# A change to a kernel

A Trainium2 kernel in raw Bass. Each change is traced through the code before it is run; then its result is given, and at the end why.

## The inputs

From the reference program:

~~~python
D_MODEL = 1024
BATCH = 1
SEQ = 128
DEPTH = 2
DEC_BATCH = 1
DEC_SEQ = 256
PAST_LEN = 128
GRID_W = 64
N_BRANCH = 4
BRANCH_W = D_MODEL // 4
HEAD_DIM = 64
Q_BLOCK = 128
NA_HEADS = BRANCH_W // HEAD_DIM
NA_WIN_R = 8
NA_WIN_C = 16
SWA_HEADS = BRANCH_W // HEAD_DIM
SWA_KV_HEADS = SWA_HEADS // 2
SWA_WINDOW = 128
SWA_BLOCK = 128
HY_WIDTH = BRANCH_W
HY_ORDER = 2
HY_FREQS = 16
HY_EMB = 1 + 2 * HY_FREQS
HY_HIDDEN = 64
HY_MIN_DECAY = 3.07
HY_MAX_DECAY = 15.35
DIFF_HD = 32
DIFF_HEADS = BRANCH_W // (2 * DIFF_HD)
D_FF = 128 * ((8 * D_MODEL // 3 + 127) // 128)
ROPE_BASE = 10000.0
EPS = 1e-6
NEG = -1e30
N_MOD = 9
NA_W = 3 * NA_HEADS * HEAD_DIM
SWA_QW = SWA_HEADS * HEAD_DIM
SWA_KVW = SWA_KV_HEADS * HEAD_DIM
SWA_W = SWA_QW + 2 * SWA_KVW
HY_IN_W = 3 * HY_WIDTH
DIFF_W = 3 * DIFF_HEADS * 2 * DIFF_HD
GATE_W = N_BRANCH * D_MODEL
SPLIT_IDX = (NA_W, NA_W + SWA_W, NA_W + SWA_W + HY_IN_W, NA_W + SWA_W + HY_IN_W + DIFF_W)
IN_W = SPLIT_IDX[-1] + GATE_W
~~~

The reference program's inputs, by name, type and shape:

~~~text
x_prompt: float32 [1, 128, 1024]
x_sample: float32 [1, 256, 1024]
cache_na_k: float32 [1, 2, 4, 128, 64]
cache_na_v: float32 [1, 2, 4, 128, 64]
cache_swa_k: float32 [1, 2, 2, 128, 64]
cache_swa_v: float32 [1, 2, 2, 128, 64]
cache_diff_k: float32 [1, 2, 4, 128, 64]
cache_diff_v: float32 [1, 2, 4, 128, 64]
c: float32 [1, 1024]
c_ctx: float32 [1024]
w_ada: float32 [2, 1024, 9216]
b_ada: float32 [2, 9216]
norm_ffn1: float32 [2, 1024]
norm_mix: float32 [2, 1024]
norm_ffn2: float32 [2, 1024]
final_norm: float32 [1024]
ffn1_w1: float32 [2, 1024, 2816]
ffn1_w3: float32 [2, 1024, 2816]
ffn1_w2: float32 [2, 2816, 1024]
ffn2_w1: float32 [2, 1024, 2816]
ffn2_w3: float32 [2, 1024, 2816]
ffn2_w2: float32 [2, 2816, 1024]
w_in: float32 [2, 1024, 6912]
w_branch: float32 [2, 4, 256, 1024]
w_out: float32 [2, 1024, 1024]
na_rpb: float32 [2, 4, 15, 31]
swa_sink: float32 [2, 4]
hy_short_w: float32 [2, 3, 768]
hy_short_b: float32 [2, 768]
hy_w1: float32 [2, 33, 64]
hy_b1: float32 [2, 64]
hy_w2: float32 [2, 64, 64]
hy_b2: float32 [2, 64]
hy_w3: float32 [2, 64, 1024]
hy_sin_freq: float32 [2, 64]
hy_log_decay: float32 [2, 1024]
hy_skip: float32 [2, 2, 256]
diff_lambda: float32 [2, 4, 32]
diff_subln: float32 [2, 64]
~~~

## The kernel

This version passes the check below. Parts that the changes do not touch are left out, as marked.

~~~python
import math
from contextlib import ExitStack
import numpy as np
import concourse.bass as bass
from concourse import mybir
F32 = mybir.dt.float32
F32R = mybir.dt.float32r
ALU = mybir.AluOpType
ACT = mybir.ActivationFunctionType
AX_X = mybir.AxisListType.X
D, T_CTX, T_DEN, DEPTH, PAST = 1024, 128, 256, 2, 128
GRID_W, WIN_R, WIN_C = 64, 8, 16
D_FF = 2816
P = 128
T = T_CTX + T_DEN
TB = T // P
C = D // P
FB = D_FF // P
N_MOD = 9
# ... lines 20 to 22 left out
GROUPS = ((0, T_CTX), (T_CTX, T))
# ... lines 24 to 30 stand in the diff
THIRDS = (8, 8, 6)
SH1, SC1, G1, SH2, SC2, G2, SH3, SC3, G3 = range(N_MOD)
N_PROJ = 22
BRANCH_ORDER = (0, 1, 3, 2)
NA, SWA, DF = range(3)
LAM_INIT = [0.8 - 0.6 * math.exp(-0.3 * l) for l in range(DEPTH)]
K_ID, K_ONES = 0, P
K_EPS = 2 * P
# ... lines 39 to 65 left out
    def __init__(self, kind, n0, tiles, l=0, which=0, hp=0, ffn=0, q=0, third=0, iters=0, first=False):
        self.kind, self.n0, self.tiles, self.l, self.which, self.hp = kind, n0, tiles, l, which, hp
        self.ffn, self.q, self.third, self.iters, self.first = ffn, q, third, iters, first
def phases():
    out, n = [], 0
    def add(kind, tiles=0, **more):
        nonlocal n
        out.append(Phase(kind, n, tiles, **more))
        n += tiles
    def feed_forward(l, ffn):
        for third, fbs in enumerate(THIRDS):
# ... lines 77 to 89 stand in the diff
ADA_FIRST = 2 * C
HEAD_PE = 7
ADA_SLOTS = 3
ADA_LAG = 3
ADA_SHARE = {(0, 0): (10, 6, 13, 6, 10, 3), (0, 1): (8, 5, 9, 5, 8, 2), (1, 0): (8, 4, 8, 4, 8, 3), (1, 1): (8, 0, 0, 0, 0, 0)}
def modulation_steps():
    at, m, groups = {}, ADA_FIRST, []
    for (l, ffn), shares in ADA_SHARE.items():
# ... lines 98 to 112 left out
def parts(tiles):
    return [(*t, part) for t in tiles for part in range(PARTS)]
def paced(tiles, side):
    out = []
    scale = len(tiles) / sum(x for x in side if not isinstance(x, tuple))
    at, done = 0.0, 0
    for x in side:
        if isinstance(x, tuple):
            out.append(x)
            continue
        at += x * scale
        upto = min(len(tiles), int(at + 0.5))
        out += tiles[done:upto]
        done = upto
    return out + tiles[done:]
# ... lines 128 to 158 left out
def staged(plan):
# ... lines 160 to 163 left out
    for s in plan:
        tile = s[0] in ("proj", "fused", "out")
# ... lines 166 to 173 left out
        if s[0] == "fused" and s[-1] == PARTS - 1:
            gates.append(("gate", *s[1:]))
            if s[1:3] == (3, C - 1):
# ... lines 177 to 183 stand in the diff
        fil += [("scale", o), 3.0]
# ... lines 185 to 192 stand in the diff
    rest = []
# ... lines 194 to 221 left out
def build(nc, w_main, w_fused, w_ada, c_rep, consts, vecs, lam, x_in, rope, bias, logdecay, kctx, vctx, mlp_w, mlp_w3, zt, dft,
          y_out, nk, nv):
    ctx = ExitStack()
    with ctx:
        def sb(name, shape, dt=F32):
            return ctx.enter_context(nc.sbuf_tensor(name, shape, dt))
# ... lines 228 to 234 stand in the diff
        vv = sb("vv", [P, V_COLS])
        mod = sb("mod", [P, N_MOD * C, 2])
        coef = sb("coef", [P, 3, C, 2])
        modb = sb("modb", [P, 2, C, 2])
        c_act = sb("c_act", [P, C, 2])
        kt = sb("kt", [P, 5, 512])
        q_swa = sb("q_swa", [P, 2, T])
        vt = sb("vt", [P, 4, 640])
        areaM, areaE, areaF = sb("areaM", [P, 3072]), sb("areaE", [P, 3072]), sb("areaF", [P, 3072])
# ... lines 244 to 249 stand in the diff
        tiny = sb("tiny", [P, 32])
        with nc.sbuf_tensor("g_hi", [P, C, T], F32R) as g_hi, nc.sbuf_tensor("g_lo", [P, C, T], F32R) as g_lo:
# ... lines 252 to 263 stand in the diff
        dft_t = areaM[:, 1536:1536 + 1280]
        na_bias = areaE[:, 0:2048].rearrange("p (b h k) -> p b h k", b=2, h=4)
        rope_t = areaE[:, 2048:3072].rearrange("p (j t) -> p j t", t=T_DEN)
        y_tok = areaE[:, 0:768].rearrange("p (k c) -> p k c", k=TB)
        spec = areaE[:, 768:2304].rearrange("p (f s c) -> p f s c", f=TB, s=2)
        spec_t = areaE[:, 2304:2816].rearrange("p (s c) -> p s c", s=2)
        sub_n, sub_o = areaE[:, 2304:2304 + T], areaE[:, 2304 + T:2304 + 2 * T]
        sq = areaF[:, :].rearrange("p (c t) -> p c t", t=T)
        sil = areaF[:, 0:2 * T].rearrange("p (s t) -> p s t", t=T)
        gf = areaF[:, 2 * T:4 * T].rearrange("p (s t) -> p s t", t=T)
        filt = areaF[:, :].rearrange("p (o f s c) -> p o f s c", o=2, f=TB, s=2)
        fw3 = areaF[0:HY_HID, 1536:2560]
        fg = areaF[0:HY_HID, 2560:2560 + T]
        rate = areaG[:, 0:1024]
        win = areaG[:, 1024:1536]
        hab = areaG[:, 1536:2048]
# ... lines 280 to 284 left out
        head_pe = [areaG[:, 1024 * i:1024 * (i + 1)] for i in range(6)]
        head_dve = [area[:, 1024 * i:1024 * (i + 1)] for area in (areaM, areaE) for i in range(3)]
        ada_raw = [areaM[:, 1024 * i:1024 * (i + 1)] for i in range(ADA_SLOTS)]
        cond_rows = areaO[:, 0:2048].rearrange("p (g k) -> p g k", g=2)
        products = areaO[:, 2048:3072]
        lam_vecs = pr[:, :, :].rearrange("p a t -> p (a t)")[:, 0:DEPTH * 128]
        ident = kk[:, K_ID:K_ID + P]
        ones = kk[:, K_ONES:K_ONES + P]
        bones = kk[:, K_BONES:K_BONES + P]
        eps = kk[:, K_EPS:K_EPS + 1]
        bank = [ctx.enter_context(nc.psum_tensor(f"bank{i}", [P, 512], F32)) for i in range(RING)]
        ps_br, ps_s, ps_t, ps_o = (ctx.enter_context(nc.psum_tensor(n, [P, 512], F32)) for n in ("ps_br", "ps_s", "ps_t", "ps_o"))
        ss, rms, inv_rms = ps_o[:, T:T + TB], tiny[:, 16:16 + TB], tiny[:, 29:29 + TB]
        vecs_in, lo_pool, xn_ready = sem("vecs_in"), sem("lo_pool"), sem("xn_ready")
        taps_h, spec_prod = sem("taps_h"), sem("spec_prod")
        consts_in, raw_in = sem("consts_in"), [sem(f"raw_in{i}") for i in range(RING)]
        hi_ready, lo_ready, tile_done, drained = sem("hi_ready"), sem("lo_ready"), sem("tile_done"), sem("drained")
        cond_act, rows_in, rows_act = sem("cond_act"), sem("rows_in"), sem("rows_act")
# ... lines 303 to 308 stand in the diff
        diag_ready, rstd_ready = sem("diag_ready"), sem("rstd_ready")
        h_ready, h_hi_ready, h_lo_ready = sem("h_ready"), sem("h_hi_ready"), sem("h_lo_ready")
        dve_order, act_order = sem("dve_order"), sem("act_order")
        lam_exp, lam_dot = sem("lam_exp"), sem("lam_dot")
# ... lines 313 to 324 left out
        merged_done, th_ready = sem("merged_done"), sem("th_ready")
        y_ready, spec_mm, spec_ready, conv_mm = sem("y_ready"), sem("spec_mm"), sem("spec_ready"), sem("conv_mm")
        out_done, kv_out, y_fin = sem("out_done"), sem("kv_out"), sem("y_fin")
        plan = mix_plan()
# ... lines 329 to 335 left out
        def out_pair(branch, blk):
            return 2 * BRANCH_ORDER.index(branch) + blk
# ... lines 338 to 344 stand in the diff
        def tile_of(step):
            return tiles[("fused" if step[0] == "gate" else step[0], *step[1:-1])]
# ... lines 347 to 350 left out
        def fcount(p):
            return FB * p.q + sum(THIRDS[:p.third])
# ... lines 353 to 360 left out
        def _(sp):
            def load(base, src, pool=None):
# ... lines 363 to 367 left out
                sp.dma_start(raw[:, slot, 0:width(base)], src).then_inc(raw_in[slot], 16)
            def load_rows(p):
                sp.wait_ge(tile_done, MIX_N0[p.l] + N_PROJ + 4 * C)
                sp.dma_start(areaO[:, 0:2048], c_rep).then_inc(rows_in, 16)
# ... lines 372 to 379 stand in the diff
            after = {}
            for p, m0, count in ADA_GROUPS:
# ... lines 382 to 419 left out
        def _(act):
            order = [0]
            def link(ins):
                order[0] += 1
                ins.then_inc(act_order, 1)
                act.wait_ge(act_order, order[0])
            def split(base, rep=0):
                if base >= N_TILES:
                    return
                slot = base % RING
                act.wait_ge(raw_in[slot], 16 * (base // RING + 1 + rep))
                if base >= RING:
                    act.wait_ge(tile_done, base - RING + 1 + 4 * rep)
                act.activation(hi[:, slot, 0:width(base)], raw[:, slot, 0:width(base)], ACT.Copy).then_inc(hi_ready, 1)
# ... lines 434 to 436 left out
            act.activation(areaO[:, 0:2048], areaO[:, 0:2048], ACT.Silu).then_inc(rows_act, 1)
            def x_square(c, drained_at):
                if drained_at is None:
                    act.wait_ge(consts_in, 32)
# ... lines 441 to 448 stand in the diff
                    for c in range(C):
                        x_square(c, None)
                    act.wait_ge(lam_dot, 1)
                    act.activation(tiny[:, 4:8], tiny[:, 0:4], ACT.Exp).then_inc(lam_exp, 1)
# ... lines 453 to 480 stand in the diff
                            act.wait_ge(drained, n0 + j - 2 + 4 * i)
                        act.activation(sil[:, s, :], bank[(n0 + j) % RING][:, 0:T], ACT.Silu).then_inc(silu_done, 1)
                peeled = int(p.first)
                for j in range(4 * peeled):
                    step(j, p.n0, fcount(p))
                    if j == 0 and p.ffn:
                        act.wait_ge(rows_in, 16 * ROWS[p.l, p.ffn])
                        act.activation(areaO[:, 0:2048], areaO[:, 0:2048], ACT.Silu).then_inc(rows_act, 1)
# ... lines 489 to 491 left out
            def down(p):
                if p.third == 2:
                    for j in range(C):
# ... lines 495 to 500 stand in the diff
                        split(p.n0 + j + AHEAD, i)
            def mix(p):
# ... lines 503 to 505 left out
                for step in plan:
                    kind = step[0]
                    if kind == "feed":
                        if tile_of(step[1:]):
# ... lines 510 to 515 stand in the diff
                        act.wait_ge(drained, at - 1)
                        act.activation(th[:, n % 2, :], bank[at % RING][:, 0:T], ACT.Tanh, scale=0.5).then_inc(th_ready, 1)
# ... lines 518 to 525 stand in the diff
                    elif kind == "taps":
# ... lines 527 to 620 left out
        def _(dve):
            order = [0]
            def link(ins):
                order[0] += 1
                ins.then_inc(dve_order, 1)
                dve.wait_ge(dve_order, order[0])
            def split(base, rep=0):
                if base >= N_TILES:
                    return
                slot = base % RING
                dve.wait_ge(hi_ready, base + 1 + 4 * rep)
                w = POOL_FROM if base in WIDE else width(base)
                dve.tensor_tensor(lo[:, slot, 0:w], raw[:, slot, 0:w], hi[:, slot, 0:w].bitcast(F32), ALU.subtract).then_inc(lo_ready, 1)
            dve.wait_ge(vecs_in, 32)
            for l in range(DEPTH):
                for i in range(2):
                    a = 128 * l + 64 * i
                    link(dve.tensor_tensor(prT[:, 0:32], lam_vecs[:, a:a + 32], lam_vecs[:, a + 32:a + 64], ALU.mult))
                    link(dve.tensor_reduce(tiny[:, 2 * l + i:2 * l + i + 1], prT[:, 0:32], AX_X, ALU.add))
            dve.memset(tiny[:, 28:29], 0.0).then_inc(lam_dot, 1)
            def lambdas():
              dve.wait_ge(lam_exp, 1)
              for l in range(DEPTH):
# ... lines 644 to 659 left out
            def scale_and_shift(p):
                modulation(p.l, (SC1, SC2, SC3)[p.which], 0)
                a = V_NORM + 3 * C * p.l + C * p.which
# ... lines 663 to 670 stand in the diff
                    dve.tensor_tensor(diag, ident.unsqueeze(1).broadcast_to([P, TB, P]), inv_rms.unsqueeze(2).broadcast_to([P, TB, P]),
                                      ALU.mult).then_inc(diag_ready, 1)
                if k == 0:
# ... lines 674 to 689 left out
                    dve.tensor_copy(mod[:, 0:HEAD_PE, :], ps_t[:, 0:2 * HEAD_PE].rearrange("p (a g) -> p a g", g=2)).then_inc(head_mod, 1)
# ... lines 691 to 697 stand in the diff
                    for c in range(C):
                        dve.scalar_tensor_tensor(h_f[:, c, :], x[:, c, :], vcol(V_FIN + c), ps_o[:, 0:T], ALU.mult, ALU.mult).then_inc(y_fin, 1)
                    return
# ... lines 701 to 723 stand in the diff
                        dve.wait_ge(tile_done, n + 1)
                        if f >= 2:
                            dve.wait_ge(g_lo_ready, f - 1)
                        dve.tensor_tensor(gf[:, j // 2 % 2, :], sil[:, j // 2 % 2, :], b, ALU.mult).then_inc(gf_ready, 1)
                        dve.tensor_tensor(g_hi[:, j // 2, :], sil[:, j // 2 % 2, :], b, ALU.mult).then_inc(drained, 2)
                    modulations(n)
            def modulations(n):
                for m in ADA_AT.get(n, ()):
                    k, slot = m - ADA_FIRST, ada_slot(m)
# ... lines 733 to 741 left out
            def add_to_x(n, c):
                dve.wait_ge(tile_done, n + 1)
                for g, (t0, t1) in enumerate(GROUPS):
# ... lines 745 to 761 stand in the diff
                if k < 4:
                    return kt[:, k - 2, 0:T], 1.0
                if k < 6:
                    return v_all[:, k - 4, :], 1.0
                if k < 8:
                    return q_swa[:, k - 6, :], 0.125
                if k == 8:
                    return kt[:, 2, 0:T], 1.0
                if k == 9:
                    return v_all[:, 2, :], 1.0
                if k < 12:
                    return q_df[:, k - 10, :], 32 ** -0.5
                if k < 14:
                    return kt[:, k - 9, 0:T], 1.0
                if k < 16:
                    return v_all[:, k - 11, :], 1.0
                return hy[:, k - 15, :], 1.0
            def mix(p):
# ... lines 780 to 782 left out
                for step in plan:
# ... lines 784 to 798 left out
                    elif kind == "gate":
# ... lines 800 to 806 left out
                        else:
                            dst = gated[:, n % 2, :]
                            if n >= 2 or i > 1:
# ... lines 810 to 822 stand in the diff
# ... lines 823 to 831 left out
                    elif kind == "taps":
# ... lines 833 to 836 left out
                        ins = dve.tensor_tensor(win, (ps_s, ps_br)[q % 2][:, :], win, ALU.mult)
# ... lines 838 to 973 left out
        def _(pool):
            def up(p):
                with pool.Fori(0, p.iters) as i:
                    for s in range(2):
                        f = fcount(p) + s
                        n = p.n0 + 2 * s + 1
                        pool.wait_ge(gf_ready, f + 1 + 2 * i)
                        pool.wait_ge(drained, n + 1 + 4 * i)
                        at = bass.ds(s + 2 * i, 1)
                        pool.tensor_tensor(g_lo[:, at, :].rearrange("p a t -> p (a t)"), gf[:, s, :],
# ... lines 984 to 995 stand in the diff
                    pool.wait_ge(tile_done, p.n0)
                    pool.dma_start(z_t, zt).then_inc(mlp_in, 16)
                    pool.dma_start(fw1, mlp_w[l, 0:HY_EMB, 0:64]).then_inc(mlp_in, 16)
# ... lines 999 to 1006 stand in the diff
                pool.wait_ge(hi_ready, base + 1)
                slot = base % RING
                pool.tensor_tensor(lo[:, slot, POOL_FROM:1280], raw[:, slot, POOL_FROM:1280],
                                   hi[:, slot, POOL_FROM:1280].bitcast(F32), ALU.subtract).then_inc(lo_pool, 1)
            def layer_loads(l):
# ... lines 1012 to 1023 left out
                    pool.wait_ge(tables_in, 16)
# ... lines 1025 to 1031 stand in the diff
                    if step[0] == "vk" and step[1] in (1, 2, 4):
                        ty = (1, 2, 4).index(step[1])
# ... lines 1034 to 1076 left out
        def _(pe):
            def ready(base, rep=0):
# ... lines 1079 to 1085 stand in the diff
                    if before is not None:
# ... lines 1087 to 1095 stand in the diff
                pe.wait_ge(head_pe_in[j % 6], 16 * (j // 6 + 1))
                for c in range(C):
# ... lines 1098 to 1104 stand in the diff
                    for b in range(TB):
# ... lines 1106 to 1113 stand in the diff
                k = nidx(p)
                if k == 0:
                    pe.wait_ge(consts_in, 32)
                    for j in range(HEAD_PE):
                        head_modulation(j)
# ... lines 1119 to 1146 stand in the diff
                    pe.wait_ge(g_lo_ready, f + c + 1)
                pe.wait_ge(silu_done, f + THIRDS[p.third])
# ... lines 1149 to 1157 left out
            def mix(p):
                l = p.l
                def have(k):
# ... lines 1161 to 1177 stand in the diff
                        def pooled(c, m=4 * C * l + C * i + n + 1):
# ... lines 1179 to 1211 left out
                    elif kind == "tapsum":
# ... lines 1213 to 1221 left out
                        last.then_inc(sum_mm, 1)
                    elif kind == "filter":
# ... lines 1224 to 1229 stand in the diff
                        for s in range(2):
                            if fc == 0:
                                last = pe.matmul(dst[:, 256 * s:256 * (s + 1)], dft_t[:, P * s:P * (s + 1)], taps[:, 0, s, :], start=True, stop=True)
# ... lines 1233 to 1357 left out
                    mix(p)
# ... lines 1359 to 1368 stand in the diff
    k[:, K_ID:K_ID + P] = np.eye(P)
# ... lines 1370 to 1419 left out
def kernel(**inp):
# ... lines 1421 to 1434 left out
    at = 0
# ... lines 1436 to 1474 left out
    bias = np.zeros((DEPTH, P, 2, 4, 256), f32)
# ... lines 1476 to 1491 left out
        bias[l] = e.reshape(4, 2, P, 256).transpose(2, 1, 0, 3)
# ... lines 1493 to 1506 left out
    ins = [nc.dram_tensor(k, w.shape, mybir.dt.from_np(w.dtype), kind="ExternalInput").ap() for k, w in arrays.items()]
# ... lines 1508 to 1517 left out
~~~

## The check

Each version is built for the chip and then run in the instruction-level simulator with its race detector on. The run must end, and the outputs must be finite and agree with the reference within bounds. A version can fail by a data race, a semaphore race, a deadlock, NaN or inf, wrong values, a read of memory that it has not written, or a refusal by the build. The simulator fills memory that was never written with NaN and refuses most reads of bytes that still belong to an earlier tile.

## Change 1, to the kernel above

~~~diff
--- before.py
+++ after.py
@@ -24,7 +24,8 @@
 RING = 4
 AHEAD = RING - 1
 PARTS = 4
-FILTER_TILES = 12
+RAW_TILES = 4
+FILTER_TILES = 13
 NA_EARLY = 3
 LAGS = (0, 0, 2, 6)
 POOL_FROM = 640
@@ -77,13 +78,13 @@
             add("up", 2 * fbs, l=l, ffn=ffn, q=2 * l + ffn, third=third, iters=fbs // 2, first=third == 0)
             add("down", C, l=l, ffn=ffn, q=2 * l + ffn, third=third)
     for l in range(DEPTH):
-        add("norm", l=l, which=0, hp=4 * l)
+        add("norm", l=l, which=0)
         feed_forward(l, 0)
-        add("norm", l=l, which=1, hp=4 * l + 1)
+        add("norm", l=l, which=1, hp=2 * l + 1)
         add("mix", N_PROJ + 5 * C, l=l)
-        add("norm", l=l, which=2, hp=4 * l + 3)
+        add("norm", l=l, which=2)
         feed_forward(l, 1)
-    add("norm", l=DEPTH - 1, which=3, hp=4 * DEPTH)
+    add("norm", l=DEPTH - 1, which=3)
     return out, n
 PHASES, N_TILES = phases()
 MIX_N0 = [p.n0 for p in PHASES if p.kind == "mix"]
@@ -177,7 +178,7 @@
                 flush(gates)
     return out
 def mix_plan():
-    fil = [1.5, ("sinmlp", 1), 5.5]
+    fil = [1.0, ("sinmlp", 0), 1.5, ("sinmlp", 1), 4.5]
     for o in range(2):
         for tk in range(TB):
             fil += [("taps", o, tk), 3.3, ("tapsum", o, tk), 0.3]
@@ -185,8 +186,7 @@
         for fc in range(TB):
             fil += [("filter", o, fc), 0.8]
     proj = [("proj", k) for k in range(N_PROJ)]
-    plan = [("sinmlp", 0)] + [s for pair in zip(parts(proj[0:1]), parts(proj[1:2])) for s in pair]
-    plan += paced(parts(proj[2:FILTER_TILES]), fil)
+    plan = paced(parts(proj[RAW_TILES:FILTER_TILES]), fil)
     na = attention_steps(NA)
     cut = na.index(("values", NA, NA_EARLY))
     turns = [("vk", 2), ("vk", 3), ("vk", 4)] + [("rope", j) for j in range(7)]
@@ -228,7 +228,7 @@
         def sem(name):
             return ctx.enter_context(nc.semaphore(name))
         x = sb("x", [P, C, T])
-        h_hi, h_lo = sb("h_hi", [P, C, T], F32R), sb("h_lo", [P, C, T], F32R)
+        h_hi, h_lo = sb("h_hi", [P, C, T + 2], F32R), sb("h_lo", [P, C, T + 2], F32R)
         raw = sb("raw", [P, RING, 1280])
         hi, lo = sb("hi", [P, RING, 1280], F32R), sb("lo", [P, RING, 1280], F32R)
         kk = sb("kk", [P, K_COLS])
@@ -244,6 +244,7 @@
         pr = sb("pr", [P, 2, T])
         prT = sb("prT", [P, T])
         diag = prT[:, :].rearrange("p (b t) -> p b t", b=TB)
+        rstd_row = prT[:, 0:T]
         with nc.sbuf_tensor("o_hi", [P, 2, 2, T], F32R) as o_hi, nc.sbuf_tensor("o_lo", [P, 2, 2, T], F32R) as o_lo:
             pass
         areaO = sb("areaO", [P, 8 * T])
@@ -252,12 +253,12 @@
             pass
         areaG = sb("areaG", [P, 2 * C * T])
         hy = areaG[:, 0:7 * T].rearrange("p (j t) -> p j t", t=T)
-        q_na = areaG[:, 7 * T:9 * T].rearrange("p (j t) -> p j t", t=T)
-        q_df = areaG[:, 9 * T:11 * T].rearrange("p (j t) -> p j t", t=T)
+        q_df = areaG[:, 7 * T:9 * T].rearrange("p (j t) -> p j t", t=T)
+        q_na = areaG[:, 9 * T:11 * T].rearrange("p (j t) -> p j t", t=T)
         v_all = areaG[:, 11 * T:16 * T].rearrange("p (j t) -> p j t", t=T)
         k_tok = areaG[:, 11 * T:11 * T + 640].rearrange("p (j t) -> p j t", t=P)
         th = q_na
-        gated = v_all[:, 2:4, :]
+        gated = v_all[:, 3:5, :]
         h_f = areaM[:, :].rearrange("p (c t) -> p c t", t=T)
         merged = h_f
         taps = areaM[:, 0:1536].rearrange("p (k s c) -> p k s c", k=TB, s=2)
@@ -303,6 +304,8 @@
         head_pe_in, head_dve_in = [sem(f"head_pe_in{i}") for i in range(6)], [sem(f"head_dve_in{i}") for i in range(6)]
         head_pe_done, head_dots, head_mod = sem("head_pe_done"), sem("head_dots"), sem("head_mod")
         sq_sum = sem("sq_sum")
+        coef_ready, raw_hi, raw_lo, raw_used = sem("coef_ready"), sem("raw_hi"), sem("raw_lo"), sem("raw_used")
+        scaled_ready, row_ready = sem("scaled_ready"), sem("row_ready")
         ada_in, ada_done = [sem(f"ada_in{i}") for i in range(ADA_SLOTS)], sem("ada_done")
         silu_done, gf_ready, g_lo_ready = sem("silu_done"), sem("gf_ready"), sem("g_lo_ready")
         sq_ready, ss_ready, rms_ready = sem("sq_ready"), sem("ss_ready"), sem("rms_ready")
@@ -338,7 +341,7 @@
         def buf(branch):
             return BRANCH_ORDER.index(branch) % 2
         BR_OF = {NA: 0, SWA: 1, DF: 3}
-        tiles = {}
+        tiles = {("proj", k): k for k in range(RAW_TILES)}
         for step in plan:
             if step[0] in ("proj", "fused", "out"):
                 tiles.setdefault(step[:-1], len(tiles))
@@ -372,8 +375,10 @@
             def load_ada(m):
                 g = group_of[m]
                 p, m0, _ = ADA_GROUPS[g]
-                if m - m0 < ADA_SLOTS:
-                    sp.wait_ge(h_lo_ready, hp8(p) + C)
+                if m - m0 < ADA_SLOTS and p.q == 0:
+                    sp.wait_ge(h_lo_ready, C)
+                elif m - m0 < ADA_SLOTS and p.ffn == 1:
+                    sp.wait_ge(h_lo_ready, C * (2 * p.l + 2) + C)
                 if m - ADA_FIRST >= ADA_SLOTS:
                     sp.wait_ge(ada_done, m - ADA_FIRST - ADA_SLOTS + 1)
                 sp.dma_start(ada_raw[ada_slot(m)], w_ada[m]).then_inc(ada_in[ada_slot(m)], 16)
@@ -441,8 +446,36 @@
                 else:
                     act.wait_ge(drained, drained_at)
                 act.activation(sq[:, c, :], x[:, c, :], ACT.Square).then_inc(sq_ready, 1)
+            def raw_high(p, c):
+                k = nidx(p)
+                act.wait_ge(coef_ready, k)
+                for g, (t0, t1) in enumerate(GROUPS):
+                    last = act.activation(h_hi[:, c, t0:t1], x[:, c, t0:t1], ACT.Identity, scale=coef[:, 0, c, g:g + 1])
+                last.then_inc(raw_hi, 1)
+            def raw_norm(p):
+                x_square(C - 1, p.n0)
+                raw_high(p, C - 1)
+                split(p.n0 + AHEAD)
+                act.preload_act_table(ACT.Sqrt)
+                act.wait_ge(ss_ready, nidx(p) + 1)
+                act.activation(rstd_row, ps_o[:, 0:T], ACT.Sqrt, bias=eps, scale=1.0 / D).then_inc(rms_ready, 1)
+                act.preload_act_table(ACT.Sin if p.which == 1 else ACT.Silu)
+                if p.which == 1:
+                    for c in range(C):
+                        affine(p, c)
+                        if c in (3, 5, 7):
+                            split(p.n0 + AHEAD + 1 + (c - 3) // 2)
+            def affine(p, c):
+                act.wait_ge(xn_ready, C * full(p) + c + 1)
+                for g, (t0, t1) in enumerate(GROUPS):
+                    last = act.activation(h_f[:, c, t0:t1], sq[:, c, t0:t1], ACT.Identity, bias=modb[:, 1, c, g:g + 1],
+                                          scale=coef[:, 0, c, g:g + 1])
+                last.then_inc(h_ready, 1)
             def norm(p):
-                if p.l + p.which:
+                if is_raw(p):
+                    raw_norm(p)
+                    return
+                if p.which == 3:
                     act.preload_act_table(ACT.Sqrt)
                     x_square(C - 1, p.n0)
                 else:
@@ -453,28 +486,34 @@
                     act.preload_act_table(ACT.Sqrt)
                 act.wait_ge(ss_ready, nidx(p) + 1)
                 act.activation(rms, ss, ACT.Sqrt, bias=eps, scale=1.0 / D).then_inc(rms_ready, 1)
-                if p.which != 3:
-                    act.preload_act_table(ACT.Sin if p.which == 1 else ACT.Silu)
                 if p.which == 3:
                     return
-                if p.n0 == 0:
-                    for n in range(AHEAD):
-                        split(n)
+                act.preload_act_table(ACT.Silu)
+                for n in range(AHEAD):
+                    split(n)
                 for c in range(C):
-                    act.wait_ge(xn_ready, C * nidx(p) + c + 1)
-                    for g, (t0, t1) in enumerate(GROUPS):
-                        last = act.activation(h_f[:, c, t0:t1], sq[:, c, t0:t1], ACT.Identity, bias=modb[:, 1, c, g:g + 1],
-                                              scale=coef[:, 0, c, g:g + 1])
-                    last.then_inc(h_ready, 1)
+                    affine(p, c)
                     if c == 2:
                         split(p.n0 + AHEAD)
             def up(p):
                 def step(j, n0, f0, i=0):
                     if n0 + j != p.n0 or not p.first:
                         split(n0 + j + AHEAD, i)
-                    if j in (0, 2):
-                        s = j // 2
-                        f = f0 + s
+                    s = j // 2
+                    f = f0 + s
+                    if p.q and j % 2 == 0:
+                        act.wait_ge(scaled_ready, f - FB + 1 + 2 * i)
+                        for g, (t0, t1) in enumerate(GROUPS):
+                            last = act.activation(sil[:, s, t0:t1], sil[:, s, t0:t1], ACT.Silu, bias=bank[(n0 + j) % RING][:, T + g:T + g + 1])
+                        last.then_inc(silu_done, 1)
+                    elif p.q:
+                        act.wait_ge(gf_ready, f + 1 + 2 * i)
+                        if isinstance(i, int):
+                            dst = g_hi[:, f - fcount(p), :]
+                        else:
+                            dst = g_hi[:, bass.ds(f - fcount(p) + 2 * i, 1), :].rearrange("p a t -> p (a t)")
+                        act.activation(dst, gf[:, s, :], ACT.Copy).then_inc(drained, 2)
+                    elif j in (0, 2):
                         act.wait_ge(tile_done, n0 + j + 1 + 4 * i)
                         if f >= 2:
                             act.wait_ge(gf_ready, f - 1 + 2 * i)
@@ -495,6 +534,8 @@
                         split(p.n0 + j + AHEAD)
                         if j:
                             x_square(j - 1, p.n0 + j)
+                            if is_raw(norm_of(p)):
+                                raw_high(norm_of(p), j - 1)
                     return
                 with act.Fori(0, 2) as i:
                     for j in range(4):
@@ -510,6 +551,7 @@
                             split(p.n0 + tile_of(step[1:]) + AHEAD)
                     elif kind == "xsquare":
                         x_square(step[1], p.n0 + tile_of(("out", step[1], 0)) + 1)
+                        raw_high(norm_of(p), step[1])
                     elif kind == "gate":
                         at, n = p.n0 + tile_of(step), step[2]
                         act.wait_ge(tile_done, at + 1)
@@ -518,8 +560,7 @@
                     elif kind == "merged":
                         c = step[1]
                         act.wait_ge(merged_done, 3 * C * l + 2 * C + c + 1)
-                        act.wait_ge(tile_done, p.n0 + N_PROJ + 4 * C)
-                        act.activation(h_hi[:, c, :], merged[:, c, :], ACT.Copy).then_inc(h_hi_ready, 1)
+                        act.activation(g_hi[:, c, :], merged[:, c, :], ACT.Copy).then_inc(h_hi_ready, 1)
                     elif kind == "sinmlp":
                         act.wait_ge(mlp_arg, 2 * l + step[1] + 1)
                         act.activation(fg, f_arg, ACT.Sin).then_inc(mlp_sin, 1)
@@ -663,8 +704,59 @@
                 w = vv[:, a:a + C].unsqueeze(2).broadcast_to([P, C, 2])
                 link(dve.scalar_tensor_tensor(coef[:, 0], modb[:, 0], 1.0, w, ALU.add, ALU.mult))
                 modulation(p.l, (SH1, SH2, SH3)[p.which], 1)
+            def raw_shift(p):
+                scale_and_shift(p)
+                link(dve.tensor_copy(h_hi[:, :, T:T + 2], modb[:, 1]))
+                dve.tensor_tensor(h_lo[:, :, T:T + 2], modb[:, 1], h_hi[:, :, T:T + 2].bitcast(F32), ALU.subtract).then_inc(coef_ready, 1)
+            def raw_low(p, c):
+                dve.wait_ge(raw_hi, C * (nidx(p) - 1) + c + 1)
+                for g, (t0, t1) in enumerate(GROUPS):
+                    last = dve.scalar_tensor_tensor(h_lo[:, c, t0:t1], x[:, c, t0:t1], coef[:, 0, c, g:g + 1],
+                                                    h_hi[:, c, t0:t1].bitcast(F32), ALU.mult, ALU.subtract)
+                last.then_inc(raw_lo, 1)
+            def raw_norm(p):
+                k = nidx(p)
+                split(p.n0 + AHEAD)
+                dve.wait_ge(rms_ready, k + 1)
+                dve.reciprocal(rstd_row, rstd_row).then_inc(row_ready, 1)
+                dve.wait_ge(row_ready, k)
+                if p.which != 1:
+                    return
+                def cast(c):
+                    dve.wait_ge(h_ready, C * full(p) + c + 1)
+                    if c < C - 1:
+                        dve.wait_ge(raw_used, (C - 1) * p.l + c + 1)
+                    else:
+                        dve.wait_ge(tile_done, p.n0 + RAW_TILES)
+                    dve.tensor_copy(h_hi[:, c, 0:T], h_f[:, c, :]).then_inc(h_hi_ready, 1)
+                def drain(j):
+                    dst, s = proj_place(j)
+                    dve.wait_ge(tile_done, p.n0 + j + 1)
+                    b = bank[(p.n0 + j) % RING]
+                    link(dve.tensor_tensor(dst, b[:, 0:T], rstd_row, ALU.mult))
+                    for g, (t0, t1) in enumerate(GROUPS):
+                        last = dve.tensor_scalar(dst[:, t0:t1], dst[:, t0:t1], b[:, T + g:T + g + 1], s, ALU.add, ALU.mult)
+                    last.then_inc(drained, 1)
+                for c in range(C):
+                    dve.tensor_tensor(sq[:, c, :], x[:, c, :], rstd_row, ALU.mult).then_inc(xn_ready, 1)
+                split(p.n0 + AHEAD + 1)
+                for c in range(4):
+                    cast(c)
+                drain(0)
+                cast(4)
+                cast(5)
+                drain(1)
+                split(p.n0 + AHEAD + 2)
+                cast(6)
+                cast(7)
+                drain(2)
+                split(p.n0 + AHEAD + 3)
+                drain(3)
             def norm(p):
                 k = nidx(p)
+                if is_raw(p):
+                    raw_norm(p)
+                    return
                 def reciprocal_root():
                     dve.wait_ge(rms_ready, k + 1)
                     link(dve.reciprocal(inv_rms, rms))
@@ -691,7 +783,7 @@
                     scale_and_shift(p)
                 if k:
                     reciprocal_root()
-                dve.wait_ge(rstd_ready, k + 1)
+                dve.wait_ge(rstd_ready, 2 if k else 1)
                 def scaled(c):
                     dve.tensor_tensor(sq[:, c, :], x[:, c, :], ps_o[:, 0:T], ALU.mult).then_inc(xn_ready, 1)
                 if p.which == 3:
@@ -701,23 +793,34 @@
                 scaled(0)
                 scaled(1)
                 for c in range(C):
-                    dve.wait_ge(h_ready, C * k + c + 1)
-                    dve.tensor_copy(h_hi[:, c, :], h_f[:, c, :]).then_inc(h_hi_ready, 1)
+                    dve.wait_ge(h_ready, c + 1)
+                    dve.tensor_copy(h_hi[:, c, 0:T], h_f[:, c, :]).then_inc(h_hi_ready, 1)
                     if c + 2 < C:
                         scaled(c + 2)
                     if c == 3:
                         split(p.n0 + AHEAD)
             def h_low(count, src, c):
                 dve.wait_ge(h_hi_ready, count + 1)
-                dve.tensor_tensor(h_lo[:, c, :], src, h_hi[:, c, :].bitcast(F32), ALU.subtract).then_inc(h_lo_ready, 1)
+                dve.tensor_tensor(g_lo[:, c, :], src, g_hi[:, c, :].bitcast(F32), ALU.subtract).then_inc(h_lo_ready, 1)
             def up(p):
-                if p.first and p.ffn == 1:
-                    dve.wait_ge(kv_out, 16 * 6 * (p.l + 1))
                 for j in range(p.tiles):
                     n = p.n0 + j
                     if j or not p.first:
                         split(n + AHEAD)
-                    if j % 2:
+                    f, s, b = fcount(p) + j // 2, j // 2 % 2, bank[n % RING]
+                    if p.q and j % 2 == 0:
+                        dve.wait_ge(tile_done, n + 1)
+                        dve.tensor_tensor(sil[:, s, :], b[:, 0:T], rstd_row, ALU.mult).then_inc(scaled_ready, 1)
+                    elif p.q:
+                        dve.wait_ge(tile_done, n + 1)
+                        dve.wait_ge(g_lo_ready, f - 1)
+                        link(dve.tensor_tensor(gf[:, s, :], b[:, 0:T], rstd_row, ALU.mult))
+                        dve.wait_ge(silu_done, f + 1)
+                        for g, (t0, t1) in enumerate(GROUPS):
+                            last = dve.scalar_tensor_tensor(gf[:, s, t0:t1], gf[:, s, t0:t1], b[:, T + g:T + g + 1], sil[:, s, t0:t1],
+                                                            ALU.add, ALU.mult)
+                        last.then_inc(gf_ready, 1)
+                    elif j % 2:
                         f = fcount(p) + j // 2
                         b = bank[n % RING][:, 0:T]
                         dve.wait_ge(silu_done, f + 1)
@@ -745,17 +848,23 @@
                     xs = x[:, c, t0:t1]
                     last = dve.scalar_tensor_tensor(xs, bank[n % RING][:, t0:t1], coef[:, 2, c, g:g + 1], xs, ALU.mult, ALU.add)
                 last.then_inc(drained, 1)
+            def raw_after(p, c):
+                if c == 0:
+                    raw_shift(p)
+                else:
+                    raw_low(p, c - 1)
+                if c == C - 1:
+                    raw_low(p, c)
             def down(p):
                 if p.third == 0:
                     residual_gate(p.l, (G1, G3)[p.ffn])
+                raw = norm_of(p) if p.third == 2 and is_raw(norm_of(p)) else None
                 for j in range(C):
                     split(p.n0 + j + AHEAD)
                     add_to_x(p.n0 + j, j)
+                    if raw is not None:
+                        raw_after(raw, j)
                     modulations(p.n0 + j)
-                    if p.third == 2 and j == C - 2:
-                        following = PHASES[[q is p for q in PHASES].index(True) + 1]
-                        if following.which < 3:
-                            scale_and_shift(following)
             def proj_place(k):
                 if k < 2:
                     return q_na[:, k, :], 0.125
@@ -810,13 +919,16 @@
                                 dve.wait_ge(merged_done, a - 1)
                         dve.scalar_tensor_tensor(dst, th[:, n % 2, :], 1.0, ps_br[:, 0:T], ALU.add, ALU.mult).then_inc(drained, 1)
                     elif kind == "merged":
-                        h_low(C * (4 * l + 2) + step[1], merged[:, step[1], :], step[1])
+                        if step[1] == 0:
+                            dve.wait_ge(kv_out, 16 * 6 * (l + 1))
+                        if step[1] >= 6:
+                            dve.wait_ge(merged_done, 3 * C * (l + 1))
+                        h_low(C * (2 * l + 2) + step[1], merged[:, step[1], :], step[1])
                     elif kind == "out":
                         c = step[1]
                         n = p.n0 + tile_of(step)
                         add_to_x(n, c)
-                        if c == C - 2:
-                            scale_and_shift(PHASES[[q is p for q in PHASES].index(True) + 1])
+                        raw_after(norm_of(p), c)
                     elif kind == "sinmlp":
                         j = step[1]
                         dve.wait_ge(mlp_mm, 2 * l + j + 1)
@@ -984,12 +1096,12 @@
                                            g_hi[:, at, :].rearrange("p a t -> p (a t)").bitcast(F32), ALU.subtract).then_inc(g_lo_ready, 1)
             def norm(p):
                 k = nidx(p)
-                for c in range(1, C - 1):
+                for c in range(1, C if is_raw(p) else C - 1):
                     pool.wait_ge(sq_ready, C * k + c + 1)
                     if c > 1:
-                        pool.wait_ge(sq_sum, (C - 2) * k + c - 1)
+                        pool.wait_ge(sq_sum, sums_before(k) + c - 1)
                     pool.tensor_tensor(sq[:, 0, :], sq[:, 0, :], sq[:, c, :], ALU.add).then_inc(sq_sum, 1)
-                if p.which == 3:
+                if p.which == 3 or p.which != 1 and is_raw(p):
                     return
                 if p.which == 1:
                     l = p.l
@@ -999,8 +1111,8 @@
                     pool.dma_start(fw2, mlp_w[l, 0:HY_HID, 64:128]).then_inc(mlp_in, 16)
                     pool.dma_start(rate, logdecay[l]).then_inc(mlp_in, 16)
                 for c in range(C):
-                    pool.wait_ge(h_hi_ready, hp8(p) + c + 1)
-                    pool.tensor_tensor(h_lo[:, c, :], h_f[:, c, :], h_hi[:, c, :].bitcast(F32), ALU.subtract).then_inc(h_lo_ready, 1)
+                    pool.wait_ge(h_hi_ready, C * p.hp + c + 1)
+                    pool.tensor_tensor(h_lo[:, c, 0:T], h_f[:, c, :], h_hi[:, c, 0:T].bitcast(F32), ALU.subtract).then_inc(h_lo_ready, 1)
             def split(base):
                 if base not in WIDE:
                     return
@@ -1025,7 +1137,7 @@
                 pool.tensor_tensor(b8, b8, m, ALU.add).then_inc(bias_ready, 1)
             def mix(p):
                 l = p.l
-                pool.wait_ge(h_lo_ready, C * (4 * l + 1) + C)
+                pool.wait_ge(h_lo_ready, C * (2 * l + 1) + C)
                 pool.dma_start(fw3, mlp_w3[l]).then_inc(filt_in, 16)
                 pool.dma_start(dft_t, dft).then_inc(filt_in, 16)
                 for step in plan:
@@ -1079,7 +1191,7 @@
                 pe.wait_ge(lo_ready, base + 1 + 4 * rep)
                 if base >= RING:
                     pe.wait_ge(drained, base - RING + 1 + 4 * rep)
-            def tile(base, a_hi, a_lo, chunks, cols, before=None, off=0, out=None, count=True, only=None):
+            def tile(base, a_hi, a_lo, chunks, cols, before=None, off=0, out=None, count=True, only=None, used=None):
                 slot = base % RING
                 dst = (bank[slot] if out is None else out)[:, 0:cols]
                 for c in range(chunks) if only is None else only:
@@ -1087,9 +1199,11 @@
                         before(c)
                     w = slice(off + P * c, off + P * (c + 1))
                     for k, (wt, ac) in enumerate(((hi, a_hi), (hi, a_lo), (lo, a_hi))):
-                        last = pe.matmul(dst, wt[:, slot, w], ac[:, c, :], start=c == 0 and k == 0, stop=c == chunks - 1 and k == 2)
+                        last = pe.matmul(dst, wt[:, slot, w], ac[:, c, 0:cols], start=c == 0 and k == 0, stop=c == chunks - 1 and k == 2)
                 if count and c == chunks - 1:
                     last.then_inc(tile_done, 1)
+                elif used is not None:
+                    last.then_inc(used, 1)
             def part_of(step):
                 return range(C // PARTS * step[-1], C // PARTS * (step[-1] + 1))
             def head_modulation(j):
@@ -1098,7 +1212,7 @@
                     last = pe.matmul(ps_t[:, 2 * j:2 * j + 2], head_pe[j % 6][:, P * c:P * (c + 1)], c_act[:, c, :], start=c == 0, stop=c == C - 1)
                 last.then_inc(head_pe_done, 1)
             def square_sums(k):
-                pe.wait_ge(sq_sum, (C - 2) * (k + 1))
+                pe.wait_ge(sq_sum, sums_before(k) + C - 2)
                 for c in (0, C - 1):
                     if c:
                         pe.wait_ge(sq_ready, C * (k + 1))
@@ -1106,8 +1220,13 @@
                         last = pe.matmul(ss[:, b:b + 1], sq[:, c, P * b:P * (b + 1)], ones[:, 0:1], start=c + b == 0,
                                          stop=c == C - 1 and b == TB - 1)
                 last.then_inc(ss_ready, 1)
+            def square_rows(p):
+                k = nidx(p)
+                pe.wait_ge(sq_sum, sums_before(k) + C - 1)
+                pe.matmul(ps_o[:, 0:256], ones, sq[:, 0, 0:256], start=True, stop=True)
+                pe.matmul(ps_o[:, 256:T], ones, sq[:, 0, 256:T], start=True, stop=True).then_inc(ss_ready, 1)
             def rstd(k):
-                pe.wait_ge(diag_ready, k + 1)
+                pe.wait_ge(diag_ready, 2 if k else 1)
                 pe.matmul(ps_o[:, 0:256], ones, prT[:, 0:256], start=True, stop=True)
                 pe.matmul(ps_o[:, 256:T], ones, prT[:, 256:T], start=True, stop=True).then_inc(rstd_ready, 1)
             def norm(p):
@@ -1119,28 +1238,44 @@
                         if j == 3:
                             square_sums(k)
                     rstd(k)
-                else:
+                elif p.which == 3:
                     square_sums(k)
                     rstd(k)
-            def first_blocks(p):
+            def first_blocks(p, norm=None):
                 n = p.n0
                 for c in range(C + max(LAGS)):
-                    if c < C:
-                        pe.wait_ge(h_lo_ready, hp8(p) + c + 1)
+                    if c < C and norm is None:
+                        pe.wait_ge(h_lo_ready, c + 1)
+                    elif c < C:
+                        pe.wait_ge(raw_lo, C * (nidx(norm) - 1) + c + 1)
                     for j, lag in enumerate(LAGS):
                         if 0 <= c - lag < C:
                             if c == lag:
                                 ready(n + j)
-                            tile(n + j, h_hi, h_lo, C, T, only=(c - lag,))
+                            tile(n + j, h_hi, h_lo, C, T if norm is None else T + 2, only=(c - lag,),
+                                 used=raw_used if norm is not None and j == RAW_TILES - 1 else None)
+                    if norm is not None and c == 2:
+                        square_rows(norm)
+            def first_tiles(p, norm):
+                def chunk(c):
+                    pe.wait_ge(raw_lo, C * (nidx(norm) - 1) + c + 1)
+                for j in range(4):
+                    ready(p.n0 + j)
+                    tile(p.n0 + j, h_hi, h_lo, C, T + 2, None if j else chunk)
+                    if j == 0:
+                        square_rows(norm)
             def up(p):
                 n0, iters = p.n0, p.iters
                 if p.first:
-                    first_blocks(p)
+                    if p.q:
+                        first_tiles(p, norm_before(p))
+                    else:
+                        first_blocks(p)
                     n0, iters = n0 + 4, iters - 1
                 with pe.Fori(0, iters) as i:
                     for j in range(4):
                         ready(n0 + j, i)
-                        tile(n0 + j, h_hi, h_lo, C, T)
+                        tile(n0 + j, h_hi, h_lo, C, T + 2 if p.q else T)
             def down(p):
                 f = FB * p.q + sum(THIRDS[:p.third])
                 def product(c):
@@ -1161,17 +1296,19 @@
                     pe.wait_ge(drained, p.n0 + k + 1)
                 if l == 0:
                     pe.wait_ge(tables_in, 16)
+                first_blocks(p, norm_before(p))
                 for step in plan:
                     kind = step[0]
                     if kind in ("proj", "fused", "out") and step[-1] == 0:
                         ready(p.n0 + tile_of(step))
                     if kind in ("proj", "out"):
                         before = None
-                        if step[1] == 0:
-                            hp = 4 * l + (1 if kind == "proj" else 2)
+                        if step[:2] in (("proj", RAW_TILES), ("out", 0)):
+                            hp = 2 * l + (1 if kind == "proj" else 2)
                             def before(c, hp=hp):
                                 pe.wait_ge(h_lo_ready, C * hp + c + 1)
-                        tile(p.n0 + tile_of(step), h_hi, h_lo, C, T, before, only=part_of(step))
+                        a_hi, a_lo = (h_hi, h_lo) if kind == "proj" else (g_hi, g_lo)
+                        tile(p.n0 + tile_of(step), a_hi, a_lo, C, T, before, only=part_of(step))
                     elif kind == "fused":
                         _, i, n, part = step
                         at = p.n0 + tile_of(step)
@@ -1224,6 +1361,7 @@
                         _, o, fc = step
                         q = 6 * l + 3 * o + fc
                         pe.wait_ge(taps_ready, 6 * l + 3 * (o + 1))
+                        have(RAW_TILES - 1)
                         if q >= 2:
                             pe.wait_ge(filt_ready, q - 1)
                         dst = (ps_o, ps_s)[q % 2]
@@ -1359,10 +1497,16 @@
 NORM_PHASES = [p for p in PHASES if p.kind == "norm"]
 def nidx(p):
     return [id(q) for q in NORM_PHASES].index(id(p))
-def hp8(p):
-    if p.kind == "norm":
-        return C * p.hp
-    return C * (4 * p.l + (0 if p.ffn == 0 else 3))
+def is_raw(p):
+    return p.kind == "norm" and p.which < 3 and nidx(p) > 0
+def full(p):
+    return p.l + 1 if p.which == 1 else 0
+def sums_before(k):
+    return (C - 2) * min(k, 1) + (C - 1) * max(k - 1, 0)
+def norm_of(p):
+    return PHASES[[q is p for q in PHASES].index(True) + 1]
+def norm_before(p):
+    return PHASES[[q is p for q in PHASES].index(True) - 1]
 def shape_constants():
     k = np.zeros((P, K_COLS), np.float64)
     i = np.arange(P)
~~~

### Trace

1. Hunks in order.
- Constants: `RAW_TILES = 4`, `FILTER_TILES` 12→13. `hp` becomes 0 for the first norm and 2l+1 for which=1.
- Plan: proj 0 to 3 leave it; `sinmlp 0` moves later.
- SBUF: `h_hi`/`h_lo` get T+2 columns; `rstd_row` aliases `prT`; `q_na`/`q_df` swap; `gated` moves to `v_all[3:5]`.
- Semaphores: `coef_ready`, `raw_hi`, `raw_lo`, `raw_used`, `scaled_ready`, `row_ready`.
- SP: `load_ada` waits change.
- ACT: `raw_high`, `raw_norm`, `affine`, a new `up` path, and merged into `g_hi`.
- DVE: `raw_shift`, `raw_low`, casts, drains, a new `up` path, moved `kv_out` wait.
- Pool: counts, `0:T` slices.
- PE: `square_rows`, `first_tiles`, `first_blocks` for mix, T+2 columns, out from `g_hi`/`g_lo`.

2. Norm numbering. There are seven norms, k = 0..6; `is_raw` holds for k = 1..5. `coef_ready` and `row_ready` gain one per raw norm, so waits for k match. `raw_hi`/`raw_lo` gain 8 each, matching `C * (nidx - 1) + c + 1`. `sq_sum` gains 6 at k=0, 7 at each raw norm, 6 at k=6; `sums_before(6)` = 6+35 = 41, and the wait is 47. `rstd_ready` and `diag_ready` fire only at k=0 and 6, so targets 1 and 2 fit.

3. `h_lo_ready`. Norm 0 gives 1..8, norm 1 of layer 0 gives 9..16 (hp=1), merged 17..24, layer 1 norm 25..32 (hp=3), merged 33..40. `C * (2*l+2)`, `C * (2*l+1) + C` and PE's `hp` agree. `xn_ready`/`h_ready` use `full` = 0, 1, 2, one group for each norm that calls `affine`.

4. Could the two extra columns be unwritten? `raw_shift` writes `h_hi[:, :, T:T+2]`, waits through `link`, then writes the `h_lo` tail before any `raw_lo` increment. The q=0 up uses T columns only; cast and Pool write `0:T`. The output is 386 fp32, 1544 bytes of a 2048-byte bank.

5. Could `raw_shift` at down tile 0 read modulation values not yet made? ADA_FIRST is 16. For (0,0), norm 1 needs m up to 39, 24 vectors; 45 precede the last down. For (0,1), layer 1's first norm needs up to m=87, 24; 35 precede. For (1,0), starting at m=101, SC2 ends at 111, 11 vectors; the first two shares already give 12. The mix norm needs SC3, ending at m=63 or 135, exactly where each ffn 0 group ends. The earlier position is covered.

6. Do `raw_high` and `raw_low` deadlock? ACT at down j squares chunk j-1 after `drained` n0+j and writes h_hi chunk j-1. DVE after `add_to_x(j)` runs `raw_low(j-1)`. At j=7 DVE also awaits chunk 7, which ACT does at the start of `raw_norm`: its wait is `drained` p.n0, already incremented by that `add_to_x`. No cycle.

7. Old h_hi readers: third-2 up tiles precede down on PE, and fused tiles precede out, so overwriting h_hi follows `tile_done`→`drained`.

8. Norm 1 into mix. PE's lags are 0, 0, 2, 6; `raw_used` fires after tile 3's chunk c for c=0..6, seven per layer, so `(C-1)*l+c+1` fits; chunk 7 waits `tile_done` n0+4. Thus a cast overwrites h_hi[c] only after its last raw use, and Pool's h_lo write follows `h_hi_ready`.

9. Is the weight ring fed? Down splits n0..n0+2; `raw_norm` splits n0+3 before waiting for the root. ACT then splits n0+4, 5, 6 after affine chunks 3, 5, 7; all eight DVE `xn_ready` writes precede the first DVE wait for them. The n0+4 split needs tile 0 done, which PE reaches at c=7 without it. The plan then starts at tile 4 and feeds n0+7. The counts join.

10. `square_rows` at c=2 waits seven Pool additions, needing only squares of x. ACT reads `ps_o` after `ss_ready`. The two `start=True` matmuls share a bank, but the Trainium skill's PSUM page says `first_mm` clears bits, not data, and neither accumulates later.

11. `rstd_row` and areaF. DVE waits `rms_ready`, inverts in place, and waits `row_ready`. `sil` occupies sq chunks 0 and 1, `gf` 2 and 3; Pool's additions and PE's read finish before that root. Drains of proj 0..3 finish in norm before mix can reuse prT.

12. New up path, q=1, first pair: f=22. DVE writes sil[0], `scaled_ready` reaches 1 = f-FB+1; ACT adds the bank's shift and applies Silu; DVE waits `silu_done` 23, writes gf, `gf_ready` 23; ACT copies to g_hi and adds 2 to `drained`. Pool awaits both before g_lo. At f=24, `g_lo_ready` 23 protects gf[0]. The last pair behaves alike. Both bank reads precede the ACT increment that frees both banks. ACT's and DVE's `drained` increments cannot interchange: down tile 0 needs all g_lo.

13. Operands: ACT's bias is a [P,1] PSUM address; DVE scalar pointers also lie in PSUM. The skill's Vector page mentions a pointer scalar in PSUM, and its PSUM page says pointer scalars do not count as tensor inputs. For ACT's bias pointer it names only SBUF pointers explicitly, so a refusal remains a small possibility.

14. The overlay: areaG is 16 blocks of T; g_hi is 0..7, g_lo 8..15. Merged g_hi covers hy (0..6) and q_df[0] (7). Hyena is branch 2, last in order, and `merged_done` for its chunk follows fused tiles that consume the finished branch. g_lo blocks 9 and 10 are `th`; DVE both reads th and writes g_lo. Blocks 11 and 12 are `k_tok`, guarded by the moved `kv_out` wait at chunk 0. Blocks 14 and 15 are `gated`, exactly g_lo[6], g_lo[7], guarded by `merged_done` 3C(l+1). The exact place of merged steps in `staged` is left out, as is the issue of the kv stores.

15. Could `gated` hit live v_all[4]? `("vk", 4)` precedes the rope turns, and gates of the second branch follow SWA attention; the PE transpose is earlier than the awaited fused tile.

16. ADA loads: ffn 1 waits for all merged h_lo, the last readers of areaM; layer 1 ffn 0 no longer meets h_f there, and slot reuse waits `ada_done`.

17. No certain fault emerges. The riskiest access is the merged write into live areaG, closed by the `merged_done` and `kv_out` waits; the residual risks are the unseen areaG views near the swapped q_na and ACT's PSUM bias. The forecast is a pass.

Verdict before the run: it passes the check (chance of passing: 75 in 100).

### Result

The version was refused by the build.

~~~text
AssertionError: assertion failed: ap_ref.space(py)? == MemoryType::SB
  line 424, in build: @block.scalar
  line 656, in _: up(p)
  line 524, in up: step(j, p.n0, fcount(p))
  line 507, in step: last = act.activation(sil[:, s, t0:t1], sil[:, s, t0:t1], ACT.Silu, bias=bank[(n0 + j) % RING][:, T + g:T + g + 1])
~~~

## Trying a fix

Step 13 found it: the assertion wants space `SB`, and the Silu call's `bias=bank[...][:, T + g:T + g + 1]` is PSUM. DVE must first copy both shift columns to SBUF; areaF's columns `4 * T:4 * T + 4` cost no space.

~~~diff
--- before.py
+++ after.py
@@ -273,4 +273,5 @@
         sil = areaF[:, 0:2 * T].rearrange("p (s t) -> p s t", t=T)
         gf = areaF[:, 2 * T:4 * T].rearrange("p (s t) -> p s t", t=T)
+        up_shift = areaF[:, 4 * T:4 * T + 4].rearrange("p (s g) -> p s g", g=2)
         filt = areaF[:, :].rearrange("p (o f s c) -> p o f s c", o=2, f=TB, s=2)
         fw3 = areaF[0:HY_HID, 1536:2560]
@@ -505,5 +506,5 @@
                         act.wait_ge(scaled_ready, f - FB + 1 + 2 * i)
                         for g, (t0, t1) in enumerate(GROUPS):
-                            last = act.activation(sil[:, s, t0:t1], sil[:, s, t0:t1], ACT.Silu, bias=bank[(n0 + j) % RING][:, T + g:T + g + 1])
+                            last = act.activation(sil[:, s, t0:t1], sil[:, s, t0:t1], ACT.Silu, bias=up_shift[:, s, g:g + 1])
                         last.then_inc(silu_done, 1)
                     elif p.q:
@@ -811,4 +812,5 @@
                     if p.q and j % 2 == 0:
                         dve.wait_ge(tile_done, n + 1)
+                        dve.tensor_copy(up_shift[:, s, :], b[:, T:T + 2])
                         dve.tensor_tensor(sil[:, s, :], b[:, 0:T], rstd_row, ALU.mult).then_inc(scaled_ready, 1)
                     elif p.q:
~~~

The bias now lies in SBUF, and the copy precedes the `scaled_ready` increment. DVE's earlier wait on `silu_done` protects reuse of each half; `rms_ready` puts the first copy after all readers of square chunk 4. No count changes. The remaining risk is a hidden second fault: DVE's own pointer scalars in PSUM may be refused likewise, or the new areaG overlays may race. A pass is somewhat likelier than a failure. Chance of passing: 62 in 100.

The patched version failed with a data race.

~~~text
RaceCondition: Single-core race (core 0)
WRITE(g_lo) without proper synchronization with prior op READ(areaG) which is DVE instruction #791, but this WRITE is only synchronized with DVE instructions through #789.
Prior Instruction I-5846 : DVE TensorScalarPtr wait:S[merged_done]>=22 out=[dt.float32@areaG_set+5760:[[6144, 128], [1, 384]]] in=[dt.float32@areaG_set+3840:[[6144, 128], [1, 384]], 1, dt.float32@ps_br_set:[[512, 128], [1, 384]]] op0=AluOpType.add reverse0=False op1=AluOpType.mult reverse1=False apply_transpose=False is_tensor_scalar_addr=False is_scalar_tensor_tensor=True is_tensor_tensor_scan=False negate_second_output=False  update:S[drained]++1
[cut]
~~~

### A second try, on top of the first

The PSUM bias fault is gone, the build accepts DVE's own PSUM pointers, and a hidden race shows. Its prior instruction is the gate of fused tile (3, 7), waiting for `merged_done` 22: it reads areaG+3840, which is `th[1]`, block 10, and writes block 15. With `g_lo` on blocks 8 to 15, block 10 is chunk 2. The cut message omits the writer; it is likely DVE's `h_low` of chunk 2, moved by the change from `h_lo` to `g_lo`. Queue order does not cover the read of #791, and the chunk's `h_hi_ready` chain reaches only #789. A wait on gate 7's own `drained` increment supplies the order. Chunk 1 lies on `th[0]`, last read by gate 6, so it gets the matching wait.

~~~diff
--- before.py
+++ after.py
@@ -924,4 +924,6 @@
                         if step[1] == 0:
                             dve.wait_ge(kv_out, 16 * 6 * (l + 1))
+                        if step[1] in (1, 2):
+                            dve.wait_ge(drained, p.n0 + tile_of(("gate", 3, C - 3 + step[1], 0)) + 1)
                         if step[1] >= 6:
                             dve.wait_ge(merged_done, 3 * C * (l + 1))
~~~

`drained` at the gate's tile number plus 1 counts that gate's increment, so both `th` reads finish before `g_lo` replaces them. Later increments on DVE come after the counted ones. Gate 7 already precedes chunk 2's write; gate 6 preceding chunk 1 is only likely, since the plan is partly left out, and otherwise the wait would deadlock. Other areaG overlays and the untested second feed-forward could hide another fault, so a pass is only moderately favoured. Chance of passing: 62 in 100.

The patched version passed the check.

The run confirms both repairs together: the SBUF bias lets the build finish, and the version with the two waits passes the check, though the patched version was not run on a chip. The patch removes the refusal and supplies the completed wait that the race detector asks for. The chunk 1 wait is not proven alone. Both instructions of the reported race are on DVE, and no run shows that a chip would break their order without the wait. The gate's tile number and the writer were inferred around left-out lines.

## Why change 1 failed

The rule is about memory space: an activation's bias pointer must be in SBUF, although `sil`, the data operand, could have been in PSUM. The builder enforces it, and the Trainium skill's activation-table page gives bias and scale as immediates or per-partition SBUF pointers. Before the change, the Silu call read the bank as data and took no bias.

The second fault is one of order. Here the check's race detector wants a completed wait between gate 7's read of `th[1]` and the later write of the same bytes, and the place of both instructions in DVE's queue does not supply it. Before the change, `h_low` wrote `h_lo`, a buffer of its own that does not overlie `th`, so the gates' reads needed no such wait.

On a chip. The build refuses this version, so no program exists and nothing reaches a chip.

The trace in hindsight. The forecast was wrong. Step 13 reached the line but did not settle it. It noted that the page names only SBUF pointers explicitly, yet called a refusal "a small possibility" and passed the kernel. It leaned on the rule that pointer scalars do not count as tensor inputs, which says nothing of where ACT's bias may live. Its other half held: the build accepted DVE's pointer scalars in PSUM. The other printed biases, `eps` and `modb[:, 1, c, g:g + 1]`, are in SBUF, so the operand was new in memory space and should have ranked first.

Step 14 also closed too early. `g_lo` blocks 9 and 10 overlie `th`, and the reason given was that DVE "both reads th and writes g_lo". That order alone is no completed wait, and the second run reported a race on block 10. The patched version waits on `drained` before chunks 1 and 2. Step 17 repeated the error when it called the merged write into `areaG` closed by the `merged_done` and `kv_out` waits: neither wait orders chunk 2's write after gate 7's read of `th[1]`.

To carry over. When a change takes a ScalarE activation's per-partition bias or scale from a new buffer, check that buffer's memory space: the skill's activation-table page allows PSUM for data operands but names SBUF for per-partition bias and scale pointers. When a change moves a VectorE write onto bytes that an earlier VectorE instruction reads, look for a completed wait or an explicit drain between the two, since queue order alone did not satisfy the race detector here.
